# A change to a kernel

A Trainium2 kernel in raw Bass. Each change is traced through the code before it is run; then its result is given, and at the end why.

## The inputs

From the reference program:

~~~python
D_MODEL = 1024
BATCH = 1
SEQ = 1024
DEPTH = 1
ATT_HEADS = 8
HEAD_DIM = 64
D_ATT = ATT_HEADS * HEAD_DIM
Q_BLOCK = 128
ATT_SCALE = HEAD_DIM ** -0.5
FORGET_BIAS_MEAN = 2.0
D_CONV = 256
CONV_WIDTH = 31
POOL_WINDOWS = (2, 4, 8, 16)
N_POOL = len(POOL_WINDOWS)
POOL_GROUP = 64
D_POOL = N_POOL * POOL_GROUP
D_MIX = D_ATT + D_CONV + D_POOL
D_IN = 3 * D_ATT + ATT_HEADS + 2 * D_CONV + D_POOL
D_FF = 2816
FFN_CONV_WIDTH = 3
EPS = 1e-6
NEG = -1e30
DEPTH_2 = 2
CHUNK = 64
N_A_LAYERS = DEPTH_2 // 2
N_B_LAYERS = DEPTH_2 - N_A_LAYERS
RET_HEADS = 8
RET_QK_DIM = D_MODEL // RET_HEADS
RET_V_DIM = 2 * RET_QK_DIM
RET_QK_WIDTH = RET_HEADS * RET_QK_DIM
RET_WIDTH = RET_HEADS * RET_V_DIM
RET_IN_WIDTH = 2 * RET_QK_WIDTH + 2 * RET_WIDTH
DIFF_HEADS = 8
DIFF_HEAD_DIM = D_MODEL // (2 * DIFF_HEADS)
DIFF_V_DIM = 2 * DIFF_HEAD_DIM
DIFF_QK_WIDTH = DIFF_HEADS * 2 * DIFF_HEAD_DIM
DIFF_WIDTH = DIFF_HEADS * DIFF_V_DIM
DIFF_IN_WIDTH = DIFF_QK_WIDTH + DIFF_WIDTH
def setup_inputs(seed=0):
    out = dict(first_inputs(seed))
    for name, value in second_inputs(seed + 1).items():
        if name != "x":
            out[name + "_2"] = value
    return out
def setup_inputs(seed=0):
    import zlib
    import numpy as np
    out = dict(_drawn_inputs(seed))
    spreads = {}
    factors = {'q_norm_g': 7.245,
     'k_norm_g': 6.254,
     'conv_ln_g': 4.063,
     'conv_ln_b': 3.712,
     'post_norm_2': 2.973,
     'kv_norm_2': 3.611,
     'lam_q2_2': 24.224,
     'lam_k2_2': 200.0,
     'sub_norm_b_2': 105.061,
     'lam_k1_2': 3.436}
    for name, (base, spread) in spreads.items():
        noise = np.random.default_rng([zlib.crc32(name.encode()), seed]).standard_normal(out[name].shape)
        drawn = base * np.exp(spread * noise) if base else spread * noise
        out[name] = __import__('jax').numpy.asarray(drawn.astype(out[name].dtype))
    for name, factor in factors.items():
        out[name] = (out[name] * factor).astype(out[name].dtype)
    return out
~~~

## The kernel

This version passes the check below. Parts that the changes do not touch are left out, as marked.

~~~python
from contextlib import ExitStack
import math
import numpy as np
import concourse.bass as bass
from concourse import mybir
from concourse.alu_op_type import AluOpType as ALU
F32 = mybir.dt.float32
F32R = mybir.dt.float32r
BF16 = mybir.dt.bfloat16
ACT = mybir.ActivationFunctionType
AX = mybir.AxisListType.X
P = 128
S = 1024
D = 1024
KT = D // P
# ... lines 16 to 19 left out
ATT_PAIRS = 4
# ... lines 21 to 23 left out
RET_HEADS = 8
DIFF_HEADS = 8
LAMBDA_INIT = 0.8 - 0.6 * math.exp(-0.3 * 1)
UNIT = 2048
# ... lines 28 to 45 left out
U_ATT = 4
U_WO = U_ATT + 2 * ATT_PAIRS
U_FFN = U_WO + 4
FF_GROUPS = FF_TILES // 2
FF_LOOPS = (FF_GROUPS - 1) // 2
U_RET = U_FFN + 3 * FF_GROUPS
U_DIFF = U_RET + 4 * RET_HEADS
U_WOB = U_DIFF + 2 * DIFF_HEADS
U_WOA = U_RET + 4 * (RET_HEADS - 1)
NU = U_WOB + 4
def build(nc, io, counts, stop=None):
    made = {"pe": {}, "act": {}, "dve": {}}
    with ExitStack() as ctx:
# ... lines 59 to 67 left out
        A = at("A", [P, KT, S], F32, 0)
# ... lines 69 to 102 left out
        TB = [TBB[:, 0:HALF], TBB[:, HALF:1024]]
        OB = [OBB[:, 0:HALF], OBB[:, HALF:1024]]
        def sem(name):
            return ctx.enter_context(nc.semaphore(name))
        pe_done, act_done, dve_done = sem("pe_done"), sem("act_done"), sem("dve_done")
        raw_full = [sem("raw_full0"), sem("raw_full1")]
        hi_full = [sem("hi_full0"), sem("hi_full1")]
        gain_in = sem("gain_in")
        gain_out = sem("gain_out")
        unit_split = sem("unit_split")
        unit_begun = sem("unit_begun")
        loaded = sem("loaded")
        x_in = [sem(f"x_in{n}") for n in range(4)]
# ... lines 116 to 121 stand in the diff
        pooled = sem("pooled")
        swapped = sem("swapped")
        swapped_first = [sem(f"swapped_first{n}") for n in range(4)]
        cleared = sem("cleared")
        def c_(name, n=0, m=None):
            a, k = CON[name]
            return con[:, a + n:a + n + (k - n if m is None else m)]
        def p_(name, n=0, m=None):
            a, k = PAR[name]
            return par[:, a + n:a + n + (k - n if m is None else m)]
        class Engine:
            def __init__(self, e, who):
                self.e, self.who, self.total = e, who, 0
# ... lines 135 to 159 left out
        def at_mark(x, other, name, i=None):
            got = counts.get(other, {}).get(x.phase)
            if got is None:
                return 1
            base, per, names = got
            return base + names[name] if i is None else i * per + (base + names[name])
# ... lines 166 to 186 left out
        def low_part(dve, n, i=None, per=0):
            s = n % 2
            full = 16 * (n // 2 + 1) if i is None else i * (8 * per) + 16 * (n // 2 + 1)
            dve.e.wait_ge(raw_full[s], full)
            dve.e.wait_ge(hi_full[s], full)
            dve.e.tensor_tensor(WL[s][:, :], RAW[:, :], WH[s][:, :].bitcast(F32),
                                ALU.subtract).then_inc(unit_split, 1)
# ... lines 194 to 247 left out
        def norm_pe(pe, ph, squares="own"):
# ... lines 249 to 251 left out
            elif squares == "own":
# ... lines 253 to 267 left out
        def root_act(act, squares):
            if squares == "own":
                for j in range(KT // 2):
                    act.e.wait_ge(x_in[j], 16)
                    act.e.activation(sq8[:, 2 * j, :], A[:, 2 * j, :], ACT.Square).then_inc(
# ... lines 273 to 277 left out
        def pairs_dve(dve, squares, lows=()):
            if squares == "own":
                for j in range(KT // 2):
                    a = 2 * j
                    dve.e.wait_ge(x_in[j], 16)
                    dve.e.tensor_tensor(sq8[:, a + 1, :], A[:, 2 * j + 1, :], A[:, 2 * j + 1, :], ALU.mult).then_inc(
# ... lines 284 to 286 left out
                    dve.e.tensor_tensor(sq8[:, a, :], sq8[:, a, :], sq8[:, a + 1, :], ALU.add).then_inc(
                        dve_done, dve.mark(f"pair{j}"))
                lam_dve(dve)
            for n in lows:
                low_part(dve, n)
# ... lines 292 to 300 left out
        def norm_dve(dve, ph, gain, squares="own", lows=()):
# ... lines 302 to 307 left out
            for k in range(KT):
# ... lines 309 to 311 left out
                dve.e.scalar_tensor_tensor(tmn[:, k % 2, :], A[:, k, :], g, rbn[:, :],
# ... lines 313 to 318 left out
        def square_act(act, k, done, buf=sqn):
# ... lines 320 to 322 left out
            act.e.activation(buf[:, 1 + (k - 1) % 3 if k else 0, :], A[:, k, :], ACT.Square).then_inc(
                act_done, act.mark(f"sq{k}"))
        def sum_dve(dve, k, buf=sqn):
# ... lines 326 to 328 left out
            dve.e.tensor_tensor(buf[:, 0, :], buf[:, 0, :], buf[:, 1 + (k - 1) % 3, :], ALU.add).then_inc(
# ... lines 330 to 335 left out
        def norm_a_act(act, ph):
            act.start(ph)
            act.e.dma_start(cosr[:, :], io["tabs"][0]).then_inc(tabs, 16)
            act.e.dma_start(sinr[:, :], io["tabs"][1]).then_inc(tabs, 16)
# ... lines 340 to 348 left out
        def xs_pieces():
            return [io["xs"].rearrange("(k p) s -> p k s", p=P)[:, 2 * n:2 * n + 2, :] for n in range(4)]
        def post_a_act(act, ph):
            total_act(act, ph, rbn)
            for k in range(KT):
                act.e.wait_ge(dve_done, at_mark(act, "dve", f"add{k}"))
                act.e.activation(HH[:, k, :], A[:, k, :], ACT.Copy).then_inc(act_done, act.mark(f"hi{k}"))
                if k >= 4:
                    act.e.wait_ge(pe_done, done_in("pe", "diff_first", f"new{k - 4}"))
                act.e.activation(sqn[:, k % 4, :], A[:, k, :], ACT.Square).then_inc(
                    act_done, act.mark(f"again{k}"))
                if k % 2:
                    act.e.dma_start(xs_pieces()[k // 2], A[:, k - 1:k + 1, :]).then_inc(spilled, 16)
        def post_dve(dve, ph, gain, xr_of, split):
            dve.start(ph)
            dve.e.wait_ge(act_done, at_mark(dve, "act", "root"))
            def low(k):
                dve.e.wait_ge(act_done, at_mark(dve, "act", f"hi{k}"))
                dve.e.tensor_tensor(HL[:, k, :], A[:, k, :], HH[:, k, :].bitcast(F32),
                                    ALU.subtract).then_inc(dve_done, dve.mark(f"lo{k}"))
            for k in range(KT):
                if k >= 2:
                    dve.e.wait_ge(dve_done, at_mark(dve, "dve", f"add{k - 2}"))
                dve.e.scalar_tensor_tensor(tmn[:, k % 2, :], A[:, k, :], p_(gain, k, 1),
# ... lines 373 to 376 left out
                dve.e.tensor_tensor(A[:, k, :], tmn[:, k % 2, :], xr_of(k), ALU.add).then_inc(dve_done, dve.mark(f"add{k}"))
# ... lines 378 to 381 left out
        def post_b_act(act, ph):
            total_act(act, ph, rbn)
            for n in range(4):
                act.e.wait_ge(dve_done, at_mark(act, "dve", f"add{2 * n + 1}"))
                act.e.dma_start(io["out"].rearrange("(k p) s -> p k s", p=P)[:, 2 * n:2 * n + 2, :],
                                A[:, 2 * n:2 * n + 2, :]).then_inc(stored, 16)
# ... lines 388 to 390 left out
        def spill(act):
            act.e.dma_start(io["xs"].rearrange("(k p) s -> p k s", p=P), A[:, :, :]).then_inc(spilled, 16)
        def idle(x, ph):
            x.start(ph)
        def high_tile(act, k):
            act.e.activation(HH[:, k, :], A[:, k, :], ACT.Copy).then_inc(act_done, act.mark(f"hi{k}"))
        def low_tile(dve, k):
            dve.e.wait_ge(act_done, at_mark(dve, "act", f"hi{k}"))
            dve.e.tensor_tensor(HL[:, k, :], A[:, k, :], HH[:, k, :].bitcast(F32),
                                ALU.subtract).then_inc(dve_done, dve.mark(f"lo{k}"))
        def out_pe(pe, ph, u0, after, order):
            pe.start(ph, after)
            dense_unit(pe, PB, u0 % 2, HH, HL, ((None, "d0"), (None, "d1")), order, None, True)
            for m in range(2, KT):
                if m % 2 == 0:
                    slot = unit(pe, u0 + m // 2)
                if m >= 2:
                    pe.e.wait_ge(dve_done, at_mark(pe, "dve", f"y{m - 2}"))
# ... lines 409 to 418 stand in the diff
                act.e.dma_start(XRB[:, 6, :], xs_pieces()[3][:, 0, :]).then_inc(x_again[3], 16)
                act.e.dma_start(xr7[:, :], xs_pieces()[3][:, 1, :]).then_inc(x_again[3], 16)
            for k in range(KT):
                square_act(act, k, lambda k: f"y{k}")
# ... lines 423 to 429 stand in the diff
                if add or m < 2:
                    ins = dve.e.tensor_tensor(A[:, m, :], A[:, m, :], PB[m % 2][:, :], ALU.add)
                else:
                    ins = dve.e.tensor_copy(A[:, m, :], PB[m % 2][:, :])
                ins.then_inc(dve_done, dve.mark(f"y{m}"))
                if m % 2 == 0 and m and u0 + m // 2 + 1 < NU:
                    low_part(dve, u0 + m // 2 + 1)
                if m >= 2:
                    sum_dve(dve, m - 1)
            sum_dve(dve, KT - 1)
        hc = at("hc", [P, 2, S], F32, 104 * K)
        cacc = at("cacc", [P, 2, S], F32, 16 * K)
        pwh = at("pwh", [P, HALF], F32R, 12 * K)
        pwl = at("pwl", [P, HALF], F32R, 14 * K)
        prod = at("prod", [P, 2, HALF], F32, 8 * K)
        ch = at("ch", [P, 2, S], F32R, 104 * K)
# ... lines 446 to 479 left out
        def mix_act(act, ph):
            act.start(ph)
            act.e.wait_ge(dve_done, at_mark(act, "dve", "z3"))
            for g in range(4):
                r = 64 * (g % 2)
                act.e.dma_start(pw[r:r + 64, g // 2, r:r + 64], io["pw"][g]).then_inc(pooled, 16)
# ... lines 486 to 493 left out
            for c in range(2):
                act.e.wait_ge(pe_done, at_mark(act, "pe", f"po{c}"))
                act.e.activation(A[:, 6 + c, :], (OBB, TBB)[c][:, :], ACT.Copy,
# ... lines 497 to 502 left out
        def mix_dve(dve, ph):
# ... lines 504 to 509 left out
            low_part(dve, U_MIX + 1)
# ... lines 511 to 519 left out
            def add(dst, a, b, name, lo=0):
                e.tensor_tensor(dst[lo:], a[lo:], b[lo:], ALU.add).then_inc(dve_done, dve.mark(name))
# ... lines 522 to 524 left out
            add(s0[:, V:], u0[:, V:], u0[:, V - 1:-1], "w2_0")
            t0, t1 = tsum[:, 0, :], tsum[:, 1, :]
            e.tensor_tensor(t0[64:, :], s0[64:, V:], s0[64:, V - 2:-2], ALU.add).then_inc(dve_done, dve.mark("w4_0"))
# ... lines 528 to 531 left out
            add(s1[:, V:], u1[:, V:], u1[:, V - 1:-1], "w2_1")
            e.tensor_tensor(t1, s1[:, V:], s1[:, V - 2:-2], ALU.add).then_inc(dve_done, dve.mark("w4_2"))
# ... lines 534 to 536 left out
            e.tensor_tensor(t1, s1[:, V:], s1[:, V - 4:-4], ALU.add).then_inc(dve_done, dve.mark("w8_0"))
# ... lines 538 to 540 left out
            e.tensor_tensor(t1[64:, :], s1[64:, V:], s1[64:, V - 8:-8], ALU.add).then_inc(dve_done, dve.mark("w16_0"))
# ... lines 542 to 544 left out
            low_part(dve, U_MIX + 2)
# ... lines 546 to 553 left out
            for c in range(2):
                dve.e.wait_ge(pe_done, at_mark(dve, "pe", f"a{c}"))
                e.tensor_tensor(hc[:, c, :], PB[c][:, :], sbm[:, c, :], ALU.mult).then_inc(dve_done, dve.mark(f"hc{c}"))
                if c == 0:
                    low_part(dve, U_MIX + 3)
                    dve.e.wait_ge(dve_done, at_mark(dve, "dve", "hc0"))
                    taps(dve, range(0, 4))
# ... lines 561 to 564 left out
            taps(dve, range(4, 8))
            dve.e.wait_ge(pe_done, at_mark(dve, "pe", "fg"))
            e.tensor_scalar(ga[:, 0, :], PB[0][0:8, :], p_("bf")[0:8], None, ALU.add).then_inc(dve_done, dve.mark("gate_z"))
            dve.e.wait_ge(dve_done, at_mark(dve, "dve", "gate_z"))
            low_part(dve, U_ATT)
# ... lines 570 to 576 left out
            e.tensor_tensor_scan(gb[:, 0, :], gb[:, 1, :], ga[:, 0, :], 0.0, ALU.add, ALU.add).then_inc(dve_done, dve.mark("g_c8"))
# ... lines 578 to 603 left out
        PT1 = work("PT1", [P, NB, P], F32, 36 * K)
        ot = work("ot", [P, NB, P], F32, 40 * K)
        oT = work("oT", [P, S], F32, 48 * K)
        sqf = [work("sqf0", [P, HALF], F32, 44 * K), work("sqf1", [P, HALF], F32, 48 * K)]
        rbf = [work("rbf0", [P, HALF], F32, 46 * K), work("rbf1", [P, HALF], F32, 50 * K)]
        sqh = work("sqh", [P, HALF], F32, 44 * K)
        rbh = work("rbh", [P, HALF], F32, 46 * K)
        cosd = work("cosd", [P, S], F32, 44 * K)
        sind = work("sind", [P, S], F32, 48 * K)
        sg = work("sg", [P, S], F32, 36 * K)
        tmpd = work("tmpd", [P, HALF], F32, 52 * K)
        xr = work("xr", [P, HALF], F32, 54 * K)
        sqd = work("sqd", [P, P], F32, 56 * K)
        DIFF_PLAN = [[("g", 0, 0, 4)], [("g", 0, 4, 8)], [("g", 1, 0, 8)], [("q", 0, 0, 8)], [("q", 1, 0, 8)],
# ... lines 618 to 623 stand in the diff
        def transposes(pe, dst, src, blocks, name):
            for c, b in enumerate(blocks):
                mm = pe.e.transpose(dst[:, c * P:(c + 1) * P], src(b), c_("ident"))
            mm.then_inc(pe_done, pe.mark(name))
        def project(pe, part, i, u0, ahead, freed, bank=DB, begun=False):
            x, h, k0, k1 = part
            u, tile = WHERE[x]
            n = u0 + u + (0 if x == "g" else 2 * ahead)
            if (x, h, k0) in (("q", 0, 0), ("v", 0, 0)) and not begun:
                unit(pe, n, i, 2)
            if k0 == 0 and freed:
                freed()
            for k in range(k0, k1):
# ... lines 637 to 652 left out
        def attend_pe(pe, i, forget, plan, u0, more, fill=None):
# ... lines 654 to 687 left out
            def turn(t, c):
                if not more and not forget and not c and t in PART_ROWS[False]:
                    part_pe(pe, t, False)
                elif not more and t and not c and not (forget and t in PART_ROWS[True]):
# ... lines 692 to 695 left out
                for g in range(1 if t < 4 else 2):
# ... lines 697 to 700 left out
                    elif t < 4:
                        if t:
                            pe.e.wait_ge(dve_done, at_mark(pe, "dve", f"pt{c}_{t - 1}_0", i))
                    elif c:
# ... lines 705 to 727 left out
            def projections(t):
                for part in plan[t]:
                    if not (more or part[0] == "g"):
                        continue
                    prev = last_evac[0]
                    def freed():
                        if prev in ("rawg0", "rawg1"):
                            pe.e.wait_ge(dve_done, at_mark(pe, "dve", prev, i))
                        elif prev is not None:
                            pe.e.wait_ge(act_done, at_mark(pe, "act", prev, i))
                        elif i is not None:
# ... lines 739 to 742 left out
            def squares(t):
                if forget and more:
# ... lines 745 to 756 left out
            for t in range(NB):
                projections(t)
                if forget and not more and t in PART_ROWS[True]:
# ... lines 760 to 776 left out
            if forget and not more:
# ... lines 778 to 781 left out
            if not more and not forget:
# ... lines 783 to 812 left out
        def rope_half_dve(dve, x, h, i, first=False):
            raw, turned = rope_buffers(x, h, i, first)
            e, cols, dst = dve.e, slice(h * HALF, (h + 1) * HALF), qN if x == "q" else kN
            nth = 64 * (2 * "qk".index(x) + h + 1)
# ... lines 817 to 820 left out
            else:
                e.wait_ge(swapped, i * 256 + nth)
            e.tensor_tensor(turned, turned, sind[:, cols], ALU.mult).then_inc(dve_done, dve.mark(f"{x}{h}s"))
            e.wait_ge(dve_done, at_mark(dve, "dve", f"{x}{h}s", i))
            e.tensor_tensor(dst[:, cols], dst[:, cols], turned, ALU.add).then_inc(dve_done, dve.mark(f"{x}{h}T"))
# ... lines 826 to 829 left out
        def attend_act(act, i, forget, plan, more, block_out=None, early=(), fill=None):
# ... lines 831 to 838 left out
            def root_of(t):
                if forget and more:
# ... lines 841 to 843 left out
            def halves_out(t):
                for x, h in ended(plan, t, "qkvg"):
                    if x == "g" or not more:
                        continue
                    elif x == "v":
                        value_half_act(act, h, i)
                    elif forget:
# ... lines 851 to 866 left out
            for t in range(NB):
# ... lines 868 to 874 left out
                if not forget and more and t == NB - 1:
                    e.wait_ge(dve_done, at_mark(act, "dve", "q1T", i))
                    e.activation(qh[:, :], qN[:, :], ACT.Copy, scale=0.125).then_inc(act_done, act.mark("cq"))
                    e.wait_ge(dve_done, at_mark(act, "dve", "k1T", i))
                    e.activation(kh[:, :], kN[:, :], ACT.Copy).then_inc(act_done, act.mark("ck"))
                halves_out(t)
                if t and more and True:
                    row_out(t - 1)
                root_of(t)
                if fill:
                    fill(t)
                for k in early[t] if t < len(early) else ():
                    if not forget and k == 0:
                        e.wait_ge(pe_done, at_mark(act, "pe", "Dg1", i))
# ... lines 889 to 896 stand in the diff
                if not (more and True):
                    row_out(t)
                    if block_out and t + 1 < NB:
                        block_out(t)
                elif block_out and t:
                    block_out(t - 1)
            if not forget:
                e.wait_ge(dve_done, at_mark(act, "dve", "rawg1", i))
                e.activation(sg[:, :], sg[:, :], ACT.Silu).then_inc(act_done, act.mark("silu"))
                e.preload_act_table_set(LN_EXP)
            if more and forget:
                e.wait_ge(dve_done, at_mark(act, "dve", "Nq1", i))
                e.activation(qT[:, :], qN[:, :], ACT.Copy, scale=0.125).then_inc(act_done, act.mark("cq"))
            if block_out:
                if more:
                    row_out(NB - 1)
                block_out(NB - 1)
            halves_out(NB if forget else NB + 1)
            if forget and more:
                row_out(NB - 1)
        def attend_dve(dve, i, forget, plan, u0, more, early=(), fill=None):
# ... lines 918 to 922 left out
            def weights(t):
# ... lines 924 to 931 left out
                else:
# ... lines 933 to 935 left out
                    for g in range(1 if t < 4 else 2):
                        cols = slice(g * HALF, min(n, g * HALF + HALF))
                        e.scalar_tensor_tensor(E0[:, cols], E1[:, cols], small[:, 8, t:t + 1], E0[:, cols],
                                               ALU.mult, ALU.add).then_inc(dve_done, dve.mark(f"w{t}_{g}"))
# ... lines 940 to 958 left out
            def halves_in(t):
                if more:
# ... lines 961 to 965 left out
            for t in range(NB):
                if forget and not more and t in PART_ROWS[True]:
# ... lines 968 to 979 left out
                if not forget and more and t == NB - 1:
# ... lines 981 to 986 left out
                if more and t == 4:
                    low_part(dve, u0 + 3, i, 2)
            if forget and not more:
                part_dve(dve, NB)
            if more:
                if forget:
                    e.wait_ge(dve_done, at_mark(dve, "dve", "Nk1", i))
                    e.tensor_copy(kT[:, :], kN[:, :]).then_inc(dve_done, dve.mark("ck"))
                low_part(dve, u0 + 4, i, 2)
        def low_scores(dve, i):
            dve.e.wait_ge(act_done, at_mark(dve, "act", "cq", i))
            dve.e.scalar_tensor_tensor(ql[:, :], qN[:, :], 0.125, qh[:, :].bitcast(F32),
                                       ALU.mult, ALU.subtract).then_inc(dve_done, dve.mark("ql"))
            dve.e.wait_ge(act_done, at_mark(dve, "act", "ck", i))
            dve.e.tensor_tensor(kl[:, :], kN[:, :], kh[:, :].bitcast(F32),
# ... lines 1002 to 1008 stand in the diff
            n = PART_ROWS[forget].index(t)
            return n // 2, slice(n % 2 * HALF, (n % 2 + 1) * HALF)
        def part_pe(pe, t, forget):
            (n, ks), (m, half) = PARTS[forget], part_of(t, forget)
            if t == PART_ROWS[forget][0]:
                unit(pe, n)
                pe.e.wait_ge(dve_done, at_mark(pe, "dve", f"lo{ks[-1]}"))
                if forget:
                    pe.e.wait_ge(act_done, at_mark(pe, "act", "crt1"))
                else:
                    pe.e.wait_ge(dve_done, at_mark(pe, "dve", "rawg1"))
            elif forget:
                pe.e.wait_ge(dve_done, at_mark(pe, "dve", f"part{t - 1}"))
# ... lines 1022 to 1026 left out
                                  HH[:, k, half], HL[:, k, half], k == ks[0], k == ks[-1])
                if pe.fresh:
                    first.then_inc(unit_begun, 1)
                    pe.fresh = False
            last.then_inc(pe_done, pe.mark(f"part{t}"))
        def whole_pe(pe, n, k, start):
            pe.e.wait_ge(dve_done, at_mark(pe, "dve", f"lo{k}"))
            for m in range(2):
                c = m * 1024 + k * P
                for h in range(2):
                    half = slice(h * HALF, (h + 1) * HALF)
                    mm3(pe, PB[m][:, half], WH[n % 2][:, c:c + P], WL[n % 2][:, c:c + P],
                        HH[:, k, half], HL[:, k, half], start, False)
        def part_act(act, t):
# ... lines 1041 to 1049 stand in the diff
            if t == PART_ROWS[True][0]:
                dve.e.wait_ge(reloaded, 16)
            dve.e.tensor_tensor(A[:, m, half], A[:, m, half], DB[:, :], ALU.add).then_inc(
                dve_done, dve.mark(f"part{t}"))
        def first_pe(pe, ph, forget, u0):
            pe.start(ph, "norm1" if forget else "post_a")
            if forget:
                pe.e.wait_ge(dve_done, done_in("dve", "mix", "gate_z"))
            slot = unit(pe, u0)
            def new_squares(k):
                pe.e.wait_ge(act_done, done_in("act", "post_a", f"again{k}"))
                halves(pe, OBB, ones[:, :], sqn[:, k % 4, :], f"new{k}", k == 0, k == KT - 1)
            dense_unit(pe, PB, slot, HH, HL, (("Dq0", "Dq1"), ("Dk0", "Dk1")), range(KT),
                       None if forget else new_squares)
# ... lines 1064 to 1143 left out
        def first_dve(dve, ph, forget, u0):
            dve.start(ph)
            low_part(dve, u0 + 1)
            if forget:
                taps(dve, range(8, 10))
            if not forget:
                dve.e.wait_ge(tabs, 64)
                dve.e.wait_ge(act_done, at_mark(dve, "act", "root"))
                for tab, name in ((cosd, "cos"), (sind, "sin")):
                    dve.e.tensor_tensor(tab[:, :], tab[:, :], rbx[:, :], ALU.mult).then_inc(dve_done, dve.mark(name))
                dve.e.wait_ge(dve_done, at_mark(dve, "dve", "sin"))
            for n, (x, h) in enumerate(FIRST):
                if not forget:
                    rope_half_dve(dve, x, h, None, True)
                    continue
                cols, dst = slice(h * HALF, (h + 1) * HALF), qN if x == "q" else kN
# ... lines 1160 to 1177 stand in the diff
        def taps(dve, js):
            for d in js:
                wd = p_("dw", CONV_W - 1 - d, 1)
                if d == 0:
                    ins = dve.e.tensor_scalar(cacc[:, 0, :], hc[:, 0, :], wd, p_("dwb", 0, 1), ALU.mult, ALU.add)
                else:
                    dve.e.wait_ge(dve_done, done_in("dve", *tap_before[0]))
                    ins = dve.e.scalar_tensor_tensor(cacc[:, 0, d:], hc[:, 0, 0:S - d], wd, cacc[:, 0, d:],
                                                     ALU.mult, ALU.add)
                ins.then_inc(dve_done, dve.mark(f"tap{d}"))
                tap_before[0] = (dve.phase, f"tap{d}")
        tap_before = [None]
        def conv_pe(pe, t):
            h, half = t // 2, slice(t // 2 * HALF, (t // 2 + 1) * HALF)
# ... lines 1192 to 1199 left out
            elif t in (1, 3):
# ... lines 1201 to 1204 left out
        def conv_act(act, t):
# ... lines 1206 to 1211 left out
            elif t in (1, 3):
# ... lines 1213 to 1218 left out
            elif t == 5:
# ... lines 1220 to 1227 left out
        def conv_dve(dve, t):
            e = dve.e
            if t in (0, 2):
                h, half = t // 2, slice(t // 2 * HALF, (t // 2 + 1) * HALF)
                e.wait_ge(pe_done, at_mark(dve, "pe", f"cm{h}"))
                for c in range(2):
                    e.scalar_tensor_tensor(cacc[:, c, half], DB[:, :], -1.0 / 256, cacc[:, c, half],
                                           ALU.mult, ALU.add).then_inc(dve_done, dve.mark(f"cen{h}{c}"))
# ... lines 1236 to 1247 left out
        def conv_out_pe(pe):
            pe.e.wait_ge(dve_done, at_mark(pe, "dve", "clo1"))
            pe.e.wait_ge(act_done, at_mark(pe, "act", f"o{NB - 1}"))
            pe.e.wait_ge(dve_done, at_mark(pe, "dve", f"part{NB}"))
            for c in range(2):
                if c:
                    whole_pe(pe, U_WO, 2, True)
# ... lines 1255 to 1273 left out
        def att_pe(pe, ph):
# ... lines 1275 to 1277 left out
            with pe.e.Fori(0, ATT_PAIRS - 1) as i:
                attend_pe(pe, i, True, ATT_PLAN, U_ATT, True)
            pe.start(ph + "_last")
            attend_pe(pe, None, True, ATT_PLAN, U_ATT, False, lambda t: conv_pe(pe, t))
            conv_out_pe(pe)
        def att_act(act, ph):
            def body(i, more):
                attend_act(act, i, True, ATT_PLAN, more, None, () if more else MIX_EARLY,
                           None if more else lambda t: conv_act(act, t))
                if not more:
# ... lines 1288 to 1300 left out
        def att_dve(dve, ph):
            def divided(i):
                dve.e.wait_ge(act_done, at_mark(dve, "act", f"o{NB - 1}", i))
                for g in range(2):
# ... lines 1305 to 1308 left out
                    dst = oT[:, cols] if i is None else A[:, bass.ds(i, 1), cols].rearrange("p a n -> p (a n)")
# ... lines 1310 to 1314 left out
            with dve.e.Fori(0, ATT_PAIRS - 1) as i:
                attend_dve(dve, i, True, ATT_PLAN, U_ATT, True)
                divided(i)
            dve.start(ph + "_last")
            attend_dve(dve, None, True, ATT_PLAN, U_ATT, False, MIX_EARLY, lambda t: conv_dve(dve, t))
# ... lines 1320 to 1354 left out
        def ffn_pe(pe, ph, steps, u0, n=None):
            pe.start(ph, "norm2" if ph == "ffn_first" else None)
            prior, offs = ffn_banks(steps), ffn_units(steps)
            def free(b, s, j, i):
# ... lines 1359 to 1361 left out
                elif i is not None:
                    pe.e.wait_ge(dve_done, at_last(pe, "dve", name[1], i))
            def body(i):
                for s, (what, half) in enumerate(steps):
# ... lines 1366 to 1375 left out
                    else:
# ... lines 1377 to 1379 left out
                        elif i is not None:
# ... lines 1381 to 1396 left out
        def ffn_act(act, ph, steps, u0, j0, n=None):
            e = act.e
            act.start(ph)
            def body(i):
                for s, (what, half) in enumerate(steps):
                    if what == "down":
                        if n is None:
                            for k in range(KT):
                                square_act(act, k, lambda k: f"y{s}_{k}")
                                e.activation(HH[:, k, :], A[:, k, :], ACT.Copy, scale=p_("pre_a", k, 1)).then_inc(
                                    act_done, act.mark(f"hi{k}"))
                        continue
                    for j in range(2):
# ... lines 1410 to 1414 left out
                        elif i is not None:
# ... lines 1416 to 1428 left out
                        elif i is not None:
# ... lines 1430 to 1433 left out
                        elif s == 0 and i is not None:
# ... lines 1435 to 1442 left out
        def gained_low(dve, k, gain):
            dve.e.wait_ge(act_done, at_mark(dve, "act", f"hi{k}"))
            dve.e.scalar_tensor_tensor(HL[:, k, :], A[:, k, :], p_(gain, k, 1), HH[:, k, :].bitcast(F32),
                                       ALU.mult, ALU.subtract).then_inc(dve_done, dve.mark(f"lo{k}"))
        def ffn_dve(dve, ph, steps, u0, j0, n=None):
# ... lines 1448 to 1458 left out
            def body(i):
                for s, (what, half) in enumerate(steps):
                    if what == "down":
                        for m in range(KT):
                            dve.e.wait_ge(pe_done, at_mark(dve, "pe", f"d{s}_{m}", i))
                            e.tensor_tensor(A[:, m, :], A[:, m, :], FF_OUT[m % 2][:, :], ALU.add).then_inc(dve_done, dve.mark(f"y{s}_{m}"))
# ... lines 1465 to 1468 left out
                            if m == (2 if s else 1):
                                low_part(dve, u0 + offs[s] + 1, i, 6)
# ... lines 1471 to 1480 left out
                    for j in range(2):
                        if j == 0 and i is None:
                            low_part(dve, u0 + 1)
                        for b, (x, buf) in enumerate((("g", G), ("v", V))):
                            tile = j0 + s + j + FF_TILES * b
                            dve.e.wait_ge(act_done, at_mark(dve, "act", f"a{x}{s}_{j}", i))
                            for t, name in ((1, f"c1{x}{s}_{j}"), (0, f"c{x}{s}_{j}")):
                                d = 2 - t
                                e.scalar_tensor_tensor(buf[:, j, d:], PB[b][:, 0:S - d],
                                                                tap(tile, t, i), buf[:, j, d:],
                                                                ALU.mult, ALU.add).then_inc(dve_done, dve.mark(name))
                                if t:
                                    dve.e.wait_ge(dve_done, at_mark(dve, "dve", name, i))
                            if b == 0 and not (j == 0 and i is None):
                                low_part(dve, u0 + offs[s] + j + 1, i, 6)
# ... lines 1496 to 1514 left out
        def gain_load(act, i, r):
            if i is not None:
                act.e.wait_ge(gain_out, i * 48 + 16 * (r + 1))
            act.e.dma_start(gs[:, :], io["units"][U_DIFF:U_WOB][gained_unit(i, r)].rearrange(
                "u p n -> p (u n)")).then_inc(gain_in, 16)
        def gain_store(act, i, r):
            act.e.wait_ge(dve_done, at_mark(act, "dve", f"gain{r}1", i))
            act.e.dma_start(io["gu"][gained_unit(i, r)].rearrange("u p n -> p (u n)"), gs[:, :]).then_inc(gain_out, 16)
# ... lines 1523 to 1543 left out
        on = work("on", [P, NB, 256], F32, 16 * K)
# ... lines 1545 to 1554 left out
        def ret_pe(pe, ph):
            pe.start(ph, "ffn_last")
            pe.iters = RET_HEADS - 1
            def gate(f, h, slot, i):
                if f:
                    pe.e.wait_ge(dve_done, at_mark(pe, "dve", f"ge0{h}", i))
                elif i is not None:
# ... lines 1562 to 1571 left out
            def body(i, u0):
# ... lines 1573 to 1629 left out
                pe.e.wait_ge(dve_done, at_mark(pe, "dve", "lo1", i))
                for m in range(2):
                    dense(pe, RET_OUT[m], slot, m, yH, yL, f"d{m}", nk=1, koff=1, woff=1024, toff=P, start=False)
                for m in range(2, KT):
                    if m == 2:
                        pe.e.wait_ge(dve_done, at_mark(pe, "dve", "yt1_1", i))
                    elif m > 3:
# ... lines 1637 to 1642 left out
        def ret_act(act, ph):
# ... lines 1644 to 1678 left out
            e.dma_start(cosd[:, :], io["tabs"][2]).then_inc(tabs, 16)
            e.dma_start(sind[:, :], io["tabs"][3]).then_inc(tabs, 16)
# ... lines 1681 to 1684 left out
        def rope(dve, src, dst, cos, sin, tmp, rows, name, i):
# ... lines 1686 to 1693 left out
            e.tensor_tensor(dst, dst, tmp[:, :], ALU.add).then_inc(dve_done, dve.mark(f"{name}T"))
# ... lines 1695 to 1701 left out
        def ret_dve(dve, ph):
# ... lines 1703 to 1733 left out
            def body(i, u0):
                low_part(dve, u0 + 1, i, 4)
# ... lines 1736 to 1740 left out
                for f in range(2):
# ... lines 1742 to 1744 left out
                    if f == 0:
                        low_part(dve, u0 + 2, i, 4)
# ... lines 1747 to 1750 left out
                for c in range(7):
# ... lines 1752 to 1756 left out
                    else:
                        dve.e.wait_ge(dve_done, at_mark(dve, "dve", f"st{c}", i))
                        ins = e.scalar_tensor_tensor(st[:, c, :], st[:, c - 1, :], ret(4, i), u, ALU.mult, ALU.add)
                    ins.then_inc(dve_done, dve.mark(f"st{c + 1}"))
                gate(0, 0, i)
                low_part(dve, u0 + 3, i, 4)
# ... lines 1763 to 1778 left out
                for m in range(KT):
                    dve.e.wait_ge(pe_done, at_mark(dve, "pe", f"d{m}", i))
                    e.tensor_tensor(A[:, m, :], A[:, m, :], RET_OUT[m][:, :], ALU.add).then_inc(dve_done, dve.mark(f"y{m}"))
                    if m == 1:
                        low_part(dve, u0 + 4, i, 4)
# ... lines 1784 to 1804 left out
            e.tensor_scalar(tinyp[:, 5:6], p_("sub"), 1.0 - LAMBDA_INIT, None, ALU.mult).then_inc(dve_done, dve.mark("sub"))
            e.tensor_copy(identb[:, :], c_("ident")).then_inc(dve_done, dve.mark("identb"))
            e.tensor_copy(maskb[:, 0, :], c_("cmask")).then_inc(dve_done, dve.mark("mask0"))
            e.tensor_copy(maskb[:, 1, :], c_("bmask")).then_inc(dve_done, dve.mark("mask1"))
        def lam_end_dve(dve):
            e = dve.e
            dve.e.wait_ge(act_done, at_mark(dve, "act", "exp"))
            e.tensor_tensor(tinyp[:, 4:5], tinyp[:, 7:8], tinyp[:, 6:7], ALU.subtract).then_inc(dve_done, dve.mark("l0"))
            dve.e.wait_ge(dve_done, at_mark(dve, "dve", "l0"))
            e.tensor_scalar(tinyp[:, 4:5], tinyp[:, 4:5], LAMBDA_INIT, None, ALU.subtract).then_inc(dve_done, dve.mark("neg_lam"))
        def diff_pe(pe, ph):
            first_pe(pe, ph + "_first", False, U_DIFF)
            pe.start(ph)
            pe.iters = DIFF_HEADS - 1
# ... lines 1819 to 1825 stand in the diff
                def block_out(t):
                    e.wait_ge(act_done, at_mark(act, "act", f"o{t}", i))
                    if t:
                        e.wait_ge(act_done, at_mark(act, "act", f"ss{t - 1}", i))
                    e.activation(sqd[:, :], ot[:, t, :], ACT.Square, accum_out=small[:, 9, t:t + 1]).then_inc(
                        act_done, act.mark(f"ss{t}"))
                    if t == NB - 1:
                        e.wait_ge(act_done, at_mark(act, "act", f"ss{NB - 1}", i))
                        e.activation(small[:, 10, :], small[:, 9, :], ACT.Ln, scale=1.0 / P,
                                     bias=epsc[:, 0:1]).then_inc(act_done, act.mark("ln"))
# ... lines 1836 to 1842 stand in the diff
                        cols = slice(g * HALF, (g + 1) * HALF)
                        e.wait_ge(dve_done, at_mark(act, "dve", f"at{g}"))
                        e.activation(HH[:, k, cols], A[:, k, cols], ACT.Copy).then_inc(
                            act_done, act.mark(f"hi{k}_{g}"))
            first_act(act, ph + "_first", False)
            act.start(ph)
            act.iters = DIFF_HEADS - 1
            with e.Fori(0, DIFF_HEADS - 1) as i:
                body(i, True)
            act.start(ph + "_last")
            body(None, False)
# ... lines 1854 to 1860 stand in the diff
                e.wait_ge(spilled, 16 + 64)
                e.wait_ge(act_done, at_mark(dve, "act", "silu", i))
                for g in range(2):
                    e.wait_ge(pe_done, at_mark(dve, "pe", f"ot{g}", i))
                    e.scalar_tensor_tensor(
                        A[:, tile_of(i, DIFF_HEADS), g * HALF:(g + 1) * HALF].rearrange("p a n -> p (a n)"),
                        TB[g][:, :], tinyp[:, 5:6], sg[:, g * HALF:(g + 1) * HALF],
                        ALU.mult, ALU.mult).then_inc(dve_done, dve.mark(f"at{g}"))
                if not more:
                    k = DIFF_HEADS - 1
                    for g in range(2):
                        cols = slice(g * HALF, (g + 1) * HALF)
                        e.wait_ge(act_done, at_mark(dve, "act", f"hi{k}_{g}"))
                        e.tensor_tensor(HL[:, k, cols], A[:, k, cols], HH[:, k, cols].bitcast(F32),
                                        ALU.subtract).then_inc(dve_done, dve.mark(f"lo{k}_0" if g == 0 else f"lo{k}"))
            first_dve(dve, ph + "_first", False, U_DIFF)
# ... lines 1877 to 1885 left out
        def _(sp):
            for n in range(4):
                sp.dma_start(A[:, 2 * n:2 * n + 2, :],
                             io["xT"].rearrange("(k p) s -> p k s", p=P)[:, 2 * n:2 * n + 2, :]).then_inc(x_in[n], 16)
            sp.dma_start(RAW[:, :], io["units"][0]).then_inc(raw_full[0], 16)
# ... lines 1891 to 1894 left out
            def plain(n, m):
                load(n, m, io["units"][n:n + 1] if isinstance(m, int) else io["units"][bass.ds(m * 2 + n, 1)])
            def gained(n, m):
                u = n - U_DIFF
                load(n, m, io["gu"][u + 2 * m:u + 2 * m + 1] if isinstance(m, int)
                     else io["gu"][bass.ds(m * 2 + u, 1)])
# ... lines 1901 to 1910 left out
            with sp.Fori(0, (U_DIFF - 2) // 2) as m:
                plain(2, m)
                plain(3, m)
            plain(U_DIFF - 1, 0)
            sp.wait_ge(gain_out, 32 * DIFF_HEADS)
            for n in range(3):
                gained(U_DIFF + n, 0)
# ... lines 1918 to 1920 left out
            with sp.Fori(0, DIFF_HEADS - 2) as i:
                gained(U_DIFF + 3, i)
                swaps(i)
                gained(U_DIFF + 4, i)
            gained(U_DIFF + 3, DIFF_HEADS - 2)
# ... lines 1926 to 1929 left out
        def _(pool):
# ... lines 1931 to 1934 left out
            def run(a, b):
                with pool.Fori(0, (b - a) // 2) as m:
                    for n in (a, a + 1):
                        high(n, m, io["units"][bass.ds(m * 2 + n, 1)])
                if (b - a) % 2:
                    high(b - 1, 0, io["units"][b - 1:b])
            ended = {}
            def product(n):
                d, c, a, b = CONV_PIECES[n]
                weight = p_("dw", CONV_W * c + CONV_W - 1 - d, 1)
                if d == 0:
                    pool.wait_ge(dve_done, done_in("dve", "mix", f"hc{c}"))
                    ins = pool.tensor_scalar(cacc[:, c, a:b], hc[:, c, a:b], weight, p_("dwb", c, 1), ALU.mult, ALU.add)
# ... lines 1948 to 1954 left out
            def total(n):
                d, c, a, b = CONV_PIECES[n]
                pool.wait_ge(conv_taps, max(ended["product", n], ended["sum" if n >= 4 else "product", n - 2]))
                if c == 0 and d == DVE_TAPS:
                    pool.wait_ge(dve_done, done_in("dve", "att_first", f"tap{DVE_TAPS - 1}"))
                pool.tensor_tensor(cacc[:, c, a:b], cacc[:, c, a:b], prod[:, n % 2, 0:b - a], ALU.add).then_inc(
# ... lines 1961 to 1969 left out
            for n in range(U_ATT + 1):
                high(n, 0, io["units"][n:n + 1])
            product(0)
            at_piece = 0
            for n, upto in ((5, 6), (6, 14), (7, 23), (8, 42), (9, 52), (10, 70), (11, 81), (None, len(CONV_PIECES))):
# ... lines 1975 to 1978 left out
                if n is not None:
                    high(n, 0, io["units"][n:n + 1])
            run(12, U_RET + 2)
            pool.wait_ge(spilled, 16)
            for k in range(KT):
                pool.memset(A[:, k, :], 0.0).then_inc(cleared, 1)
            run(U_RET + 2, U_DIFF)
            pool.wait_ge(gain_out, 32 * DIFF_HEADS)
            with pool.Fori(0, DIFF_HEADS) as m:
                for u in range(2):
                    high(U_DIFF + u, m, io["gu"][bass.ds(m * 2 + u, 1)])
            run(U_WOB, NU)
        @block.tensor
        def _(e):
# ... lines 1993 to 1997 left out
            if STOP > 3:
                out_pe(pe, "w_out", U_WO, "att_last", (3, 4, 5))
# ... lines 2000 to 2016 left out
        def _(e):
            act = Engine(e, "act")
            e.dma_start(par[:, :], io["par"]).then_inc(loaded, 16)
            e.dma_start(con[:, :], io["con"]).then_inc(loaded, 16)
# ... lines 2021 to 2025 left out
            if STOP > 3:
                out_act(act, "w_out", True)
# ... lines 2028 to 2034 left out
                diff_act(act, "diff")
                out_act(act, "w_out_b", False)
                post_b_act(act, "post_b")
            act.start("store")
            e.wait_ge(stored, 64)
            act.close()
        @block.vector
        def _(e):
            dve = Engine(e, "dve")
            dve.start("set")
            e.memset(ones[:, :], 1.0).then_inc(dve_done, dve.mark("ones"))
            e.memset(epsc[:, :], EPS).then_inc(dve_done, dve.mark("eps"))
            e.memset(mean1[:, :], 1.0 / P).then_inc(dve_done, dve.mark("mean1"))
            norm_dve(dve, "norm1", "norm1", lows=(U_MIX,))
# ... lines 2049 to 2055 stand in the diff
                ret_tabs_dve(dve, "norm_a")
                ret_dve(dve, "ret")
                post_dve(dve, "post_a", "post_a", lambda k: XR[:, k, :], True)
            if STOP > 6:
                diff_dve(dve, "diff")
                out_dve(dve, "w_out_b", U_WOB, False)
                post_dve(dve, "post_b", "post_b", xr_last, False)
            idle(dve, "store")
            dve.close()
    return made
def constants():
    con = np.zeros((P, NCON), np.float32)
    def put(name, a):
        c, n = CON[name]
# ... lines 2070 to 2097 left out
def lay_out(x):
# ... lines 2099 to 2139 left out
    for n in range(4):
        two(U_WO + n, *(cols(x["w_out"][0], (2 * n + j) * P) for j in range(2)))
# ... lines 2142 to 2161 left out
    for h in range(DIFF_HEADS):
        n = U_DIFF + 2 * h
# ... lines 2164 to 2166 left out
def program(new, arrays, stop=None):
    counts = {}
    for _ in range(2):
        nc = new("TRN2", target_bir_lowering=False, num_devices=1)
        io = {n: nc.dram_tensor(n, a.shape, F32, kind="ExternalInput").ap() for n, a in arrays.items()}
        io["out"] = nc.dram_tensor("out", (D, S), F32, kind="ExternalOutput").ap()
        io["xs"] = nc.dram_tensor("xs", (D, S), F32, kind="Internal").ap()
        io["gu"] = nc.dram_tensor("gu", (2 * DIFF_HEADS, P, UNIT), F32, kind="Internal").ap()
        counts = build(nc, io, counts, stop)
    return nc
def kernel(**inputs):
# ... lines 2178 to 2182 left out
    arrays = {"con": con, "par": par, "tabs": tabs, "units": units, "pw": np.ascontiguousarray(x["pool_w"][0]),
              "xT": np.ascontiguousarray(x["x"][0].T)}
# ... lines 2185 to 2187 left out
~~~

## The check

Each version is built for the chip and then run in the instruction-level simulator with its race detector on. The run must end, and the outputs must be finite and agree with the reference within bounds. A version can fail by a data race, a semaphore race, a deadlock, NaN or inf, wrong values, a read of memory that it has not written, or a refusal by the build. The simulator fills memory that was never written with NaN and refuses most reads of bytes that still belong to an earlier tile.

## Change 1, to the kernel above

~~~diff
--- before.py
+++ after.py
@@ -116,6 +116,7 @@
         tabs = sem("tabs")
         spilled = sem("spilled")
         reloaded = sem("reloaded")
+        rest_reloaded = sem("rest_reloaded")
         x_again = [sem(f"x_again{n}") for n in range(4)]
         stored = sem("stored")
         conv_taps = sem("conv_taps")
@@ -409,10 +410,7 @@
                 dense(pe, PB[m % 2], slot, m % 2, HH, HL, f"d{m}")
         def out_act(act, ph, add):
             act.start(ph)
-            if add:
-                act.e.dma_start(A[:, 2:KT, :], io["xT"].rearrange("(k p) s -> p k s", p=P)[:, 2:KT, :]).then_inc(
-                    reloaded, 16)
-            else:
+            if not add:
                 act.e.wait_ge(spilled, 16 + 64)
                 for n in range(3):
                     act.e.dma_start(XRB[:, 2 * n:2 * n + 2, :], xs_pieces()[n]).then_inc(x_again[n], 16)
@@ -423,7 +421,7 @@
         def out_dve(dve, ph, u0, add, nth=0):
             dve.start(ph)
             if add:
-                dve.e.wait_ge(reloaded, 16 * nth)
+                dve.e.wait_ge(rest_reloaded, 16 * nth)
             low_part(dve, u0 + 1)
             for m in range(KT):
                 dve.e.wait_ge(pe_done, at_mark(dve, "pe", f"d{m}"))
@@ -618,6 +616,7 @@
                      [("k", 0, 0, 8)], [("k", 1, 0, 8)], [("v", 0, 0, 8)], [("v", 1, 0, 2)], [("v", 1, 2, 8)]]
         ATT_PLAN = [[("q", 0, 0, 8)], [("q", 1, 0, 8)], [("k", 0, 0, 4)], [("k", 0, 4, 8)],
                     [("k", 1, 0, 4)], [("k", 1, 4, 8)], [("v", 0, 0, 4)], [("v", 0, 4, 8)], [("v", 1, 0, 8)]]
+        LAST_PLAN = [[("g", 0, 0, 8)], [("g", 1, 0, 8)]] + [[] for _ in range(8)]
         WHERE = {"q": (0, 0), "k": (0, 1), "g": (1, 0), "v": (1, 1)}
         def ended(plan, t, names):
             return [(x, h) for x, h, _, k1 in plan[t] if k1 == KT and x in names]
@@ -889,8 +888,8 @@
                     high_tile(act, k)
                 if not more and not forget and t in PART_ROWS[False]:
                     part_act(act, t)
-                if not more and forget and t == 4:
-                    reload_act(act)
+                if not more and forget and t in RELOADS:
+                    reload_act(act, t)
                 if t + 1 < NB:
                     exps(t + 1, 0)
                     exps(t + 1, 1)
@@ -1002,7 +1001,7 @@
                                 ALU.subtract).then_inc(dve_done, dve.mark("kl"))
         HEADS = {True: ATT_PAIRS, False: DIFF_HEADS}
         MIX_EARLY = ((6,), (7,), (0,), (1,), (2,))
-        DIFF_EARLY = ((), (), (0, 1), (2, 3), (4, 5), (6,))
+        DIFF_EARLY = ((), (0,), (1, 2), (3,), (4,), (5,), (6,))
         PARTS = {True: (U_WO, (6, 7, 0, 1)), False: (U_WOB, (0, 1, 2, 3))}
         PART_ROWS = {True: (5, 6, 7, 8), False: (4, 5, 6, 7)}
         def part_of(t, forget):
@@ -1041,9 +1040,12 @@
             m, half = part_of(t, False)
             act.e.wait_ge(pe_done, at_mark(act, "pe", f"part{t}"))
             act.e.activation(A[:, m, half], DB[:, :], ACT.Copy).then_inc(act_done, act.mark(f"part{t}"))
-        def reload_act(act):
-            act.e.wait_ge(dve_done, at_mark(act, "dve", "lo1"))
-            act.e.dma_start(A[:, 0:2, :], io["xT"].rearrange("(k p) s -> p k s", p=P)[:, 0:2, :]).then_inc(reloaded, 16)
+        RELOADS = {4: ("lo1", 0), 5: ("lo2", 2), 6: ("lo2", 6), 7: ("clo1", 4)}
+        def reload_act(act, t):
+            ready, k = RELOADS[t]
+            act.e.wait_ge(dve_done, at_mark(act, "dve", ready))
+            act.e.dma_start(A[:, k:k + 2, :], io["xT"].rearrange("(k p) s -> p k s", p=P)[:, k:k + 2, :]).then_inc(
+                reloaded if t == 4 else rest_reloaded, 16)
         def part_dve(dve, t):
             m, half = part_of(t, True)
             dve.e.wait_ge(pe_done, at_mark(dve, "pe", f"part{t}"))
@@ -1160,18 +1162,19 @@
                 dve.e.wait_ge(act_done, at_mark(dve, "act", f"rr{x}{h}"))
                 dve.e.scalar_tensor_tensor(dst[:, cols], dst[:, cols], p_(f"{x}g"), rbf[n % 2][:, :],
                                            ALU.mult, ALU.mult).then_inc(dve_done, dve.mark(f"N{x}{h}"))
-                if n < 3:
+                if n < 2:
                     taps(dve, range(10 + n, 11 + n))
+                elif n == 2:
+                    low_part(dve, u0 + 2)
             if forget:
                 dve.e.wait_ge(dve_done, at_mark(dve, "dve", "Nk1"))
                 dve.e.tensor_copy(kT[:, :], kN[:, :]).then_inc(dve_done, dve.mark("ck"))
             else:
                 dve.e.wait_ge(spilled, 16 + 64)
                 low_scores(dve, None)
-            low_part(dve, u0 + 2)
-            if forget:
-                taps(dve, range(13, DVE_TAPS))
-        DVE_TAPS = 14
+            if not forget:
+                low_part(dve, u0 + 2)
+        DVE_TAPS = 12
         CONV_PIECES = [(d, c, max(lo, d), lo + HALF) for c in (1, 0) for d in range(0 if c else DVE_TAPS, CONV_W)
                        for lo in (0, HALF)]
         CONV_OPS = 2 * len(CONV_PIECES) - 2
@@ -1819,7 +1822,7 @@
             with pe.e.Fori(0, DIFF_HEADS - 1) as i:
                 attend_pe(pe, i, False, DIFF_PLAN, U_DIFF, True)
             pe.start(ph + "_last")
-            attend_pe(pe, None, False, DIFF_PLAN, U_DIFF, False)
+            attend_pe(pe, None, False, LAST_PLAN, U_DIFF, False)
         def diff_act(act, ph):
             e = act.e
             def body(i, more):
@@ -1836,7 +1839,7 @@
                         e.wait_ge(act_done, at_mark(act, "act", "ln", i))
                         e.activation(small[:, 11, :], small[:, 10, :], ACT.Exp, scale=-0.5).then_inc(
                             act_done, act.mark("root"))
-                attend_act(act, i, False, DIFF_PLAN, more, block_out, () if more else DIFF_EARLY)
+                attend_act(act, i, False, DIFF_PLAN if more else LAST_PLAN, more, block_out, () if more else DIFF_EARLY)
                 if not more:
                     k = DIFF_HEADS - 1
                     for g in range(2):
@@ -1854,7 +1857,7 @@
         def diff_dve(dve, ph):
             e = dve.e
             def body(i, more):
-                attend_dve(dve, i, False, DIFF_PLAN, U_DIFF, more, () if more else DIFF_EARLY)
+                attend_dve(dve, i, False, DIFF_PLAN if more else LAST_PLAN, U_DIFF, more, () if more else DIFF_EARLY)
                 e.wait_ge(act_done, at_mark(dve, "act", "root", i))
                 e.tensor_tensor(ot[:, :, :], ot[:, :, :], small[:, 11, :].unsqueeze(2).to_broadcast([P, NB, P]),
                                 ALU.mult).then_inc(dve_done, dve.mark("on"))
@@ -2049,7 +2052,7 @@
             if STOP > 1: mix_dve(dve, "mix")
             if STOP > 2: att_dve(dve, "att")
             if STOP > 3:
-                out_dve(dve, "w_out", U_WO, True, 2)
+                out_dve(dve, "w_out", U_WO, True, 3)
                 norm_dve(dve, "norm2", "norm2", "summed")
             if STOP > 4: ffn(dve, ffn_dve, "tile")
             if STOP > 5:
~~~

### Trace

1. Hunks in order.
- New semaphore `rest_reloaded`.
- `out_act` no longer issues the DMA into `A[:, 2:KT, :]` when `add` is true.
- `out_dve` waits on `rest_reloaded` with `16 * nth`.
- `LAST_PLAN`: ten rows, `g` half 0 in row 0 and half 1 in row 1.
- `attend_act` calls `reload_act(act, t)` for each t in `RELOADS`.
- `DIFF_EARLY` spreads tiles 0 to 6 over rows 1 to 6.
- `reload_act` issues four DMAs of two tiles each: A[0:2] at t=4, A[2:4] at t=5, A[6:8] at t=6, A[4:6] at t=7.
- `first_dve`: taps only for n < 2, and `low_part(dve, u0 + 2)` moves to n == 2 in the forget case. `DVE_TAPS` goes from 14 to 12.
- `diff_pe`, `diff_act` and `diff_dve` use `LAST_PLAN` for the last head.
- `out_dve(..., True, 3)`.

2. Semaphore counts. `reloaded` now has one increment of 16, at t=4. `part_dve` waits `reloaded, 16` at its first row, t=5, so the value 16 can come only from the A[0:2] load. `rest_reloaded` gets 16 at each of t=5, 6 and 7, which makes 48, and `out_dve` waits 16 * 3 = 48. The Trainium skill's DMA page says a semaphore shared by DMAs in flight tells nothing at an intermediate value; here only the full total is waited for, so all three loads have landed. These counts close.

3. Taps. `first_dve` does 8 and 9, then n=0 gives 10 and n=1 gives 11. `DVE_TAPS` = 12, so taps 0 to 11 are DVE's, and Pool takes d from 12 for c = 0. Pool waits for `tap{DVE_TAPS - 1}` = tap11 in `att_first`, a mark that exists. Pieces: c=1 gives 31 * 2 = 62 and c=0 gives 19 * 2 = 38, 100 in all against 96 before. The list ends in `(None, len(CONV_PIECES))` and `CONV_OPS` follows the length. No tap is skipped or doubled.

4. Is the moved `low_part(dve, u0 + 2)` early for its slot? `low_part` waits `raw_full` and `hi_full` for its slot before it writes WL. The high copy goes into the same slot first; Pool's guard inside `high` is left out. The call order of units, u0+1 then u0+2, is unchanged, and the non-forget branch still calls it once at the end. The printed lines show no fault.

5. `LAST_PLAN`. With more false, `projections` skips every part except `g`, so q, k and v rows were already empty for the last head. Row 0 now does k 0 to 8 of g0 and row 1 does g1. `halves_out(NB + 1)` indexes row 9; ten rows give indices 0 to 9, in bounds. Tile 0 is converted at t=1 behind `e.wait_ge(pe_done, ... "Dg1")`, and Dg1 is issued by PE in its row 1, so HH[0] is rewritten after the last g read. Tiles 1 to 6 follow that wait on the same engine's queue. `part_pe` at t=4 waits lo3, and tile 3 is now early at t=3, as the unit's tiles 0 to 3 need. Tile 7 is handled after attention. This part closes.

6. Reload at t=4: A[0:2] waits lo1. `MIX_EARLY` puts tile 1 at t=3, after 6, 7 and 0, so A[0] and A[1] have been read by the hi and lo passes. At t=6, A[6:8] waits lo2, which follows lo6 and lo7 in DVE order; the skill's Vector page has held-instruction rules, but the marks are completion increments and lo7 lies three rows earlier. Closed.

7. Which bytes does A[2:4] cover? A is `at("A", [P, KT, S], F32, 0)`; one tile is 1024 * 4 = 4096 bytes per partition. Taking K = 1024, which the offsets imply, A[2] is 8K to 12K, A[3] is 12K to 16K, and A[4:6] is 16K to 24K. Other names on those bytes: `prod` at 8K (4 KiB), `pwh` at 12K (512 * 4 = 2 KiB), `pwl` at 14K (2 KiB), `cacc` at 16K (8 KiB). So A[3] is exactly `pwh` and `pwl`, and A[4:6] is `cacc`.

8. Does the wait on clo1 cover `cacc`? clo1 is the low part of the convolution's second tile, after the centred data has been consumed into `ch`; the A[4:6] load waits for it. Whether clo1 depends on an ACT instruction after the t=7 reload lies in left-out lines of `conv_dve`. `conv_out_pe`, which comes after clo1, is not an input to it as printed.

9. Does lo2 cover `pwh` and `pwl`? lo2 is DVE's `HL[:, 2, :]` subtraction, row 4 of `MIX_EARLY`. The reader of `pwh`/`pwl` must be TensorE: they are F32R high and low halves of 512 columns, which fits a 256 x 256 pointwise weight as two K tiles of 256 (the pooling weights are `pw`, two blocks of 128 columns, a different size).

10. When does TensorE read them? The data operand is `ch` with its low part, complete only at clo1. `conv_out_pe` begins with a wait on clo1, then on `o{NB - 1}` and `part{NB}`, and loops over two output tiles c. Its matmul lines are left out, but the split data it waits for is the product's input, so the reads of `pwh`/`pwl` fall after row 7. ACT issues the A[2:4] DMA at row 5, after lo2 of row 4. It precedes ACT's own row 7, where `o7` is produced, so the load lands before or during those reads.

11. Is there an edge that closes it? The DMA waits for lo2 only, and PE waits for clo1, o7 and part8. None is a wait on `rest_reloaded`, and the DMA waits for no PE mark of the pointwise product. In the old code the load of A[2:8] was issued by `out_act`, after the whole `att_last` ACT phase; moving it to row 5 dropped that order. The write of x columns over the weights and the read by TensorE are unordered. Values would also be wrong, since x would stand where the weights were.

12. Weighing. Counts, taps and the last-head plan hold. The A[2:4] load at t=5 writes over `pwh`/`pwl` with no order against their expected readers in `conv_out_pe`. The uncertainty is that those matmul lines are left out. The race detector should report the overlap before a comparison of outputs, so the forecast is a data race.

Verdict before the run: it fails with a data race (chance of passing: 24 in 100).

### Result

The version failed with a data race.

~~~text
RaceCondition: Single-core race (core 0)
READ(pwh_80) without proper synchronization with prior op WRITE(A_49) that updates rest_reloaded to 16, but this READ only waited on rest_reloaded >= 0. The prior op is SDMA packets on HWDGE queue of Activation (qActDynamicHW) engines 0,1,2,3,4,5,6,7,8,9,10,11,12,13,14,15 (#7 on engine 0).
Prior Instruction I-6715 : ACT DMACopy wait:S[dve_done]>=324 out=[dt.float32@A_49_set+2048:[[8192, 128], [1024, 2], [1, 1024]]] in=[dt.float32@xT_set+262144:[[1024, 128], [131072, 2], [1, 1024]]] queue=qActDynamicHW mode=Copy oob_is_err=True cce_op=AluOpType.bypass single_packet=False ant_dge_precooked=True  update:S[rest_reloaded]+=16
Current Instruction I-2410 :  PE Matmult wait:S[dve_done]>=352 out=[dt.float32@OBB_set:[[1024, 128], [1, 512]]] in=[dt.float32r@ch_83_set:[[2048, 128], [1, 512]], dt.float32r@pwh_80_set:[[512, 128], [1, 128]]] start_tensor_calc=True stop_tensor_calc=False tile_size=(128, 128) tile_position=(0, 0) 
~~~

## Trying a fix

Step 11 of the trace, with the overlap from step 7, found this fault. The message's `WRITE(A_49)` at offset 2048 is the row 5 load of A[2:4], raising `rest_reloaded`; its `READ(pwh_80)` with `ch_83` is the TensorE convolution product, waiting only on `dve_done>=352`.

~~~diff
--- before.py
+++ after.py
@@ -411,5 +411,8 @@
         def out_act(act, ph, add):
             act.start(ph)
-            if not add:
+            if add:
+                act.e.dma_start(A[:, 2:4, :], io["xT"].rearrange("(k p) s -> p k s", p=P)[:, 2:4, :]).then_inc(
+                    rest_reloaded, 16)
+            else:
                 act.e.wait_ge(spilled, 16 + 64)
                 for n in range(3):
@@ -1041,5 +1044,5 @@
             act.e.wait_ge(pe_done, at_mark(act, "pe", f"part{t}"))
             act.e.activation(A[:, m, half], DB[:, :], ACT.Copy).then_inc(act_done, act.mark(f"part{t}"))
-        RELOADS = {4: ("lo1", 0), 5: ("lo2", 2), 6: ("lo2", 6), 7: ("clo1", 4)}
+        RELOADS = {4: ("lo1", 0), 6: ("lo2", 6), 7: ("clo1", 4)}
         def reload_act(act, t):
             ready, k = RELOADS[t]
~~~

The A[2:4] load returns to `out_act`, where the passing version loaded A[2:8] over the same weights. The other loads stay early. `rest_reloaded` still receives three increments of 16, so the wait for 48 holds. The remaining risks are left-out late accesses to A[4:8], especially the `cacc` bytes after `clo1`, and a later fault in the `LAST_PLAN` head, which this stop may have hidden. A pass is more likely than not. Chance of passing: 76 in 100.

The patched version passed the check.

The run confirms the repair in the simulator; the version was not run on a chip. It cures the fault by returning A[2:4] to `out_act`, and relies on left-out ACT waits. It gives up the early load of tile 2 as well, though the weights lie under tile 3. The matmul in the message carries only the wait `dve_done>=352`. `conv_out_pe` also has PE wait for `o{NB - 1}` on `act_done`, which follows the issue of the row 5 load on ACT but does not show that its data has landed. The pass does not prove the other hunks singly.

## Why change 1 failed

A read and a write of the same bytes on different engines or DMA queues need an order between them, made by a wait or a chain of waits; the rule comes from the message and the code. Before the change, `out_act` issued the load of `A[:, 2:KT, :]` after the ACT phase of the last attention pair. The ACT waits that end that phase are left out.

A chip could compute wrong values: the Trainium skill's architecture page calls unsynchronised concurrent access to one memory a real hazard, and x can replace the weights before the matmul (not run).

The trace in hindsight. Step 7 decided it by placing `pwh` and `pwl` exactly under `A[3]`, and steps 9 and 11 hold on the missing order. Steps 9 and 10 inferred the reader from sizes and waits, since the matmul lines are left out; the message confirms it. Step 10 goes too far where it says that the load lands before or during those reads: the order of issue sets no limit on when a DMA lands, and it could also land after them.

Step 8 left open whether clo1 needs an ACT instruction after the t=7 reload, and step 4 the Pool guard. The patched version keeps the load of tiles 4 and 5 behind clo1 and keeps the moved `low_part`, so the check accepts both.

To carry over. When a reload is moved earlier in a kernel with hand-placed buffers, list every name that shares each reloaded byte range and find, for each, an order from that name's last read or write to the load, such as a wait, an explicit drain or a chain of waits; a mark that frees one tile need not free the next.
